# A change to a kernel

A Trainium2 kernel in raw Bass. Each change is traced through the code before it is run; then its result is given, and at the end why.

## The inputs

From the reference program:

~~~python
D_MODEL = 1024
BATCH = 1
SEQ = 128
DEPTH = 4
DEC_BATCH = 1
DEC_SEQ = 512
PAST_LEN = 128
GRID_W = 64
N_MIXERS = 3
N_HEADS = 16
N_KV_HEADS = 4
HEAD_DIM = D_MODEL // N_HEADS
Q_PER_KV = N_HEADS // N_KV_HEADS
QKV_DIM = (N_HEADS + 2 * N_KV_HEADS) * HEAD_DIM
WINDOW = 128
BLOCK = 128
ROPE_THETA = 10000.0
POOL_WINDOWS = (2, 4, 8, 16)
N_POOL_GROUPS = 4
POOL_GROUP_DIM = D_MODEL // N_POOL_GROUPS
N_FFT_GROUPS = 4
FFT_GROUP_DIM = D_MODEL // N_FFT_GROUPS
D_FF = ((8 * D_MODEL // 3 + 127) // 128) * 128
CONV_W = 3
EPS = 1e-6
NEG_INF = -1e30
N_ATTN_LAYERS = (DEPTH + 2) // 3
N_POOL_LAYERS = (DEPTH + 1) // 3
N_FFT_LAYERS = DEPTH // 3
kernel_name = 'hybrid_diffusion_prefix_trunk_step'
_drawn_inputs = setup_inputs
def setup_inputs(seed: int = 0) -> dict:
    key = jax.random.key(seed)
    ks = jax.random.split(key, 24)
    def nrm(k, shape, scale=1.0):
        return jax.random.normal(k, shape, jnp.float32) * scale
    cache_shape = (DEC_BATCH, N_ATTN_LAYERS, PAST_LEN, N_KV_HEADS, HEAD_DIM)
    return {
        'x_prompt': nrm(ks[0], (BATCH, SEQ, D_MODEL)),
        'x_sample': nrm(ks[1], (DEC_BATCH, DEC_SEQ, D_MODEL)),
        'cache_k': nrm(ks[2], cache_shape),
        'cache_v': nrm(ks[3], cache_shape),
        'c': nrm(ks[4], (DEC_BATCH, D_MODEL)),
        'c_ctx': nrm(ks[5], (D_MODEL,)),
        'norm_mix': 1.0 + nrm(ks[6], (DEPTH, D_MODEL), 0.1),
        'norm_ffn': 1.0 + nrm(ks[7], (DEPTH, D_MODEL), 0.1),
        'ada_w': nrm(ks[8], (DEPTH, D_MODEL, 6 * D_MODEL), 0.5 * D_MODEL ** -0.5),
        'ada_b': nrm(ks[9], (DEPTH, 6 * D_MODEL), 0.02),
        'attn_w_qkv': nrm(ks[10], (N_ATTN_LAYERS, D_MODEL, QKV_DIM), D_MODEL ** -0.5),
        'attn_q_norm': 1.0 + nrm(ks[11], (N_ATTN_LAYERS, HEAD_DIM), 0.1),
        'attn_k_norm': 1.0 + nrm(ks[12], (N_ATTN_LAYERS, HEAD_DIM), 0.1),
        'attn_sink': nrm(ks[13], (N_ATTN_LAYERS, N_HEADS)),
        'attn_w_o': nrm(ks[14], (N_ATTN_LAYERS, N_HEADS * HEAD_DIM, D_MODEL), (N_HEADS * HEAD_DIM) ** -0.5),
        'pool_w': nrm(ks[15], (N_POOL_LAYERS, N_POOL_GROUPS, POOL_GROUP_DIM, POOL_GROUP_DIM), POOL_GROUP_DIM ** -0.5),
        'pool_scale': 1.0 + nrm(ks[16], (N_POOL_LAYERS, D_MODEL), 0.1),
        'fnet_w': nrm(ks[17], (N_FFT_LAYERS, D_MODEL, D_MODEL), D_MODEL ** -0.5),
        'ffn_w_in': nrm(ks[18], (DEPTH, D_MODEL, 2 * D_FF), D_MODEL ** -0.5),
        'ffn_conv_w': nrm(ks[19], (DEPTH, CONV_W, 2 * D_FF), CONV_W ** -0.5),
        'ffn_conv_b': nrm(ks[20], (DEPTH, 2 * D_FF), 0.02),
        'ffn_w_out': nrm(ks[21], (DEPTH, D_FF, D_MODEL), D_FF ** -0.5),
    }
def setup_inputs(seed=0):
    import zlib
    import numpy as np
    out = dict(_drawn_inputs(seed))
    spreads = {}
    factors = {'cache_k': 3.174, 'attn_q_norm': 8.0, 'attn_sink': 8.0, 'ffn_conv_b': 5.079}
    for name, (base, spread) in spreads.items():
        noise = np.random.default_rng([zlib.crc32(name.encode()), seed]).standard_normal(out[name].shape)
        drawn = base * np.exp(spread * noise) if base else spread * noise
        out[name] = __import__('jax').numpy.asarray(drawn.astype(out[name].dtype))
    for name, factor in factors.items():
        out[name] = (out[name] * factor).astype(out[name].dtype)
    return out
~~~

## The kernel

This version passes the check below. Parts that the changes do not touch are left out, as marked.

~~~python
from contextlib import ExitStack
import numpy as np
import concourse.bass as bass
from concourse import mybir
F32 = mybir.dt.float32
F32R = mybir.dt.float32r
ALU = mybir.AluOpType
ACT = mybir.ActivationFunctionType
P = 128
D = 1024
KT = D // P
LAT, CTX = 512, 128
LAT0, CTX0 = 1, 514
NT = 644
NH = NT // 2
DEPTH = 4
KINDS = ("attn", "pool", "fnet", "attn")
HD = 64
# ... lines 19 to 21 left out
HALF = FT // 2
# ... lines 23 to 32 left out
MIX_UNITS = {"attn": 20, "pool": 0, "fnet": 8}
FFN_UNITS = 2 * (2 * HALF + KT)
FIRST_CHUNKS = 2 * D // AW
COND_COLS = 62
ROW_COLS = 32
SH0 = NT - 2
# ... lines 39 to 44 stand in the diff
        self.eng, self.sem, self.n, self.off = eng, sem, 0, 0
    def link(self, ins):
        self.n += 1
# ... lines 48 to 54 left out
def build(nc, t):
    with ExitStack() as ctx:
        def sb(name, shape, dt=F32, stack=None):
            return (stack or ctx).enter_context(nc.sbuf_tensor(name, shape, dt))
        def sem(name):
            return ctx.enter_context(nc.semaphore(name))
        x = sb("x", [P, KT, NT])
        h_hi = sb("h_hi", [P, KT, NT], F32R)
        h_lo = sb("h_lo", [P, KT, NT], F32R)
# ... lines 64 to 69 left out
        mods = [sb(f"mods{s}", [P, 48, 2]) for s in range(2)]
        ada_bias = sb("ada_bias", [P, DEPTH, 48, 2])
        gains = sb("gains", [P, DEPTH, 2, KT, 2])
# ... lines 73 to 75 left out
        conv = sb("conv", [P, DEPTH * 2 * FT, 4])
# ... lines 77 to 85 left out
        u_pad = [sb(f"u_pad{s}", [P, NT + 2]) for s in range(2)]
        rstd = sb("rstd", [P, NT])
        rms = sb("rms", [P, 5, 2])
        inv_rms = sb("inv_rms", [P, 5, 2])
        with ExitStack() as a:
            sq = [sb(f"sq{s}", [P, NT], F32, a) for s in range(2)]
            sq_sum = sb("sq_sum", [P, NT], F32, a)
            inv_wide = sb("inv_wide", [P, 5, P], F32, a)
            sb("unused", [P, NT - 5 * P], F32, a)
            xn = [sb(f"xn{s}", [P, NT], F32, a) for s in range(2)]
        with ExitStack() as a:
            conv_out = [sb(f"conv_out{s}", [P, NT], F32, a) for s in range(2)]
            gate_act = sb("gate_act", [P, NT], F32, a)
            prod = sb("prod", [P, NT], F32, a)
            scaled = [sb(f"scaled{s}", [P, NT], F32, a) for s in range(2)]
        with ExitStack() as a:
            sb("unused_attn", [P, 4 * (NT + 4)], F32, a)
            third_prob = sb("prob2", [P, 2, 516], F32, a)
        tmp_store = sb("tmp_store", [P, 6 * (NT + 12)])
        with ExitStack() as a:
            f_hi = sb("f_hi", [P, HALF, NT], F32R, a)
            f_lo = sb("f_lo", [P, HALF, NT], F32R, a)
        with ExitStack() as a:
            qkv = sb("qkv", [P, 12, NT], F32, a)
# ... lines 110 to 120 left out
        with ExitStack() as a:
            z = [sb(f"z{s}", [P, 5 * P], F32, a) for s in range(2)]
            h_whole = sb("h_whole", [P, KT, NT], F32, a)
            sb("unused_pool", [P, 2 * HALF * NT + 16 - 10 * P - KT * NT], F32, a)
# ... lines 125 to 138 left out
        assert stage_store is not None and tmp_store is not None
        ps = ctx.enter_context(nc.psum_tensor("ps", [P, 8, 512], F32))
        INV_LAT, INV_CTX = 4, 5
# ... lines 142 to 146 left out
        x_in = sem("x_in")
        stage_in = sem("stage_in")
        raw_in = [sem(f"raw_in{s}") for s in range(2)]
# ... lines 150 to 155 stand in the diff
        sq_added = sem("sq_added")
        sum_done = sem("sum_done")
        heads_summed = sem("heads_summed")
# ... lines 159 to 168 left out
        xn_made = sem("xn_made")
        hh_made = sem("hh_made")
        hl_made = sem("hl_made")
# ... lines 172 to 199 left out
        pool_done = sem("pool_done")
        pool_taken = sem("pool_taken")
# ... lines 202 to 214 left out
        def sq_base(layer, second):
            return SQ0[layer] + (KT + (10 if KINDS[layer] == "attn" else 0) if second else 0)
        def low_base(layer, second):
            return KT * (2 * layer + second - (layer > 1 or (layer == 1 and second)))
        def rms_base(layer, second):
            return RMS0[layer] + (1 + (10 if KINDS[layer] == "attn" else 0) if second else 0)
        def last_update(layer, second, kk):
            return UNIT0[layer] + (MIX_UNITS[KINDS[layer]] if second else 0) - KT + kk
        def explicit(layer, second):
            return KINDS[layer] in ("pool", "fnet") and not second
# ... lines 225 to 231 left out
        for layer, kind in enumerate(KINDS):
# ... lines 233 to 250 left out
        TOKEN_BLOCKS = [LAT0 + P * n for n in range(LAT // P)] + [CTX0]
# ... lines 252 to 261 left out
        def _(sp):
            def load_unit(u, par, k, src):
                if not isinstance(u, int) or u >= 2:
                    sp.wait_ge(lo_made, u - 1)
                sp.dma_start(w_raw[par][:, 0:k, :], src).then_inc(raw_in[par], 16)
# ... lines 267 to 270 left out
            def load_chunk(c, par, src):
                if not isinstance(c, int) or c >= 2:
                    sp.wait_ge(ada_mm, c - 1)
                sp.dma_start(ada_w[par][:], src).then_inc(ada_in[par], 16)
# ... lines 275 to 295 left out
            for layer, kind in enumerate(KINDS):
                u0 = UNIT0[layer]
                if layer and kind != "pool":
                    load_units(u0, 2)
                    sp.wait_ge(unit_done, u0)
# ... lines 301 to 324 left out
                for half in range(2):
                    ub = u0 + MIX_UNITS[kind] + half * (2 * HALF + KT)
# ... lines 327 to 332 left out
                    with sp.Fori(0, HALF // 2) as i:
                        for n in range(4):
                            load_unit(i * 4 + (ub + n), n % 2, KT, looped(t["w_in"], KT, i * 4 + (up_row + n)))
                            if n % 2 and layer + 1 < DEPTH:
                                if kind == "pool":
# ... lines 338 to 340 left out
                    load_units(ub + 2 * HALF - 2, 2)
                    if layer + 1 < DEPTH:
                        for c in range(c0 + HALF - 1, c0 + HALF + 1):
                            load_chunk(c, c % 2, chunk_rows(c))
                    with sp.Fori(0, KT // 2) as i:
                        for n in range(2):
                            load_unit(i * 2 + (ub + 2 * HALF + n), n, HALF,
                                      looped(t["w_out"], HALF, i * 2 + ((2 * layer + half) * KT + n)))
                    if half and layer + 1 < DEPTH and KINDS[layer + 1] == "pool":
                        sp.wait_ge(ada_mm, NCH * (layer + 2))
                        sp.dma_start(ada_w[0][:], t["w_pool"]).then_inc(w_pool_in, 16)
            for o in range(KT):
                wait_taken(sp, UNIT0[DEPTH] - KT + o)
# ... lines 354 to 356 left out
        def _(pool):
# ... lines 358 to 365 left out
            for hx in (h_hi, h_lo):
                for a0, n in PADS:
                    pool.memset(hx[:, :, a0:a0 + n].bitcast(F32), 0.0).then_inc(setup_done, 1)
            for layer in range(DEPTH):
                for second in (False, True):
# ... lines 371 to 376 left out
                    if KINDS[layer] == "attn" and not second:
# ... lines 378 to 381 left out
                        for w in range(w0, w0 + 40):
# ... lines 383 to 388 left out
                                pool.wait_ge(t_done, 2 * (w - 2))
                            pool.tensor_copy(prob[w % 3][:, :, end:end + 1].rearrange("p h c -> p (h c)"),
# ... lines 391 to 402 stand in the diff
                    b_hi, b_lo = rhs(kk)
                    for n, (w, b) in enumerate(((w_hi, b_hi), (w_hi, b_lo), (w_lo, b_hi))):
                        for hf in range(2):
# ... lines 406 to 412 stand in the diff
                return f_hi[:, kk, :], f_lo[:, kk, :]
            def unit_pair(u, layer, second):
                def tile(s, kk):
                    if kk == 0:
                        pe.wait_ge(lo_made, u + s + 1)
                        if u:
                            wait_taken(pe, u - 2 + s)
                    pe.wait_ge(hl_made, low_base(layer, second) + kk + 1)
                    for n, (w, b) in enumerate(((w_hi, h_hi), (w_hi, h_lo), (w_lo, h_hi))):
                        for hf in range(2):
                            mm = pe.matmul(ps[:, 2 * s + hf, 0:NH], w[s][:, kk, :],
                                           b[:, kk, hf * NH:(hf + 1) * NH],
                                           start=(kk == 0 and n == 0), stop=(kk == KT - 1 and n == 2))
                    if kk == KT - 1:
                        mm.then_inc(unit_done, 1)
                together = 5
                for kk in range(together):
                    tile(0, kk)
                    tile(1, kk)
                sum_squares(layer, second)
                for s in range(2):
                    for kk in range(together, KT):
                        tile(s, kk)
                        if (s, kk) == (1, 5):
                            turn_back(rms_base(layer, second))
            def block_sums(src, sel, cols):
                for tb in range(5):
                    at = TOKEN_BLOCKS[tb]
                    c0 = SUMS.start + 2 * tb
                    mm = pe.matmul(ps[:, INV_CTX, c0:c0 + cols], src[:, at:at + P], sel, start=True, stop=True)
                return mm
            def turn_back(r):
                pe.wait_ge(inv_made, r + 1)
                for tb in range(5):
                    out = ps[:, INV_LAT, tb * P:(tb + 1) * P] if tb < 4 else ps[:, INV_CTX, 0:P]
                    mm = pe.transpose(out, inv_wide[:, tb, :], ident[:])
                mm.then_inc(inv_turned, 1)
            def sum_squares(layer, second):
                m = 2 * layer + second
                pe.wait_ge(sq_added, (KT - 1) * (m + 1))
                if m:
                    pe.wait_ge(rstd_made, m)
                if second and KINDS[layer] == "attn":
                    pe.wait_ge(ol_made, 40 * (layer // 3 + 1))
                block_sums(sq_sum, ones[:], 1).then_inc(sum_done, 1)
# ... lines 458 to 464 left out
            def turn_heads(layer, i):
                turn_back(RMS0[layer] + 1 + i)
            def chunk_turn(c):
                return c // 2 if c < 2 else c // 2 - (FIRST_CHUNKS - 2) // 2
            def ada_multiply(batch, b, par, turn, out=ADA_APART):
# ... lines 470 to 472 left out
                else:
                    weights = ada_w[par]
                    pe.wait_ge(ada_in[par], turn * 16 + 16)
# ... lines 476 to 479 left out
                for r in range(2):
                    for j in range(4):
                        mm = pe.matmul(out[0][32 * j:32 * j + 32, :],
# ... lines 483 to 485 left out
                mm.then_inc(ada_mm, 1)
            def ada_turn(batch, out=ADA_APART):
                pe.wait_ge(ada_row, batch + 1)
                for n in range(CT):
                    mm = pe.matmul(out[1][:, n * ROW_COLS:(n + 1) * ROW_COLS], ada_rows[:, n * P:(n + 1) * P],
                                   pick[:], start=True, stop=True)
                mm.then_inc(ada_col, 1)
# ... lines 493 to 499 left out
            for layer, kind in enumerate(KINDS):
                u0 = UNIT0[layer]
                if explicit(layer, False):
                    sum_squares(layer, False)
# ... lines 504 to 510 stand in the diff
                        if n >= 3:
                            turn_heads(layer, n - 3)
                    sum_heads(layer, 9)
                    for v in range(2):
                        if v or a:
                            pe.wait_ge(v_ready, 2 * a + v)
                        for tb in range(5):
                            at = TOKEN_BLOCKS[tb]
                            mm = pe.transpose(ps[:, 6 + tb // 4, (tb % 4) * P:(tb % 4 + 1) * P],
                                              qkv[:, V0 + v, at:at + P], ident[:])
                        mm.then_inc(v_turned, 1)
# ... lines 522 to 526 left out
                    def scores(w):
# ... lines 528 to 532 left out
                        for hd in range(2):
# ... lines 534 to 538 left out
                            mm = pe.matmul(out[:, lo:hi], q, qkv[rows, K0 + ga, first:first + hi - lo],
                                           start=True, stop=True)
                            if nb < 4:
                                mm = pe.matmul(out[:, 384:512], q, ck[rows, ga, :], start=True, stop=True)
                            mm.then_inc(s_done, 1)
                    def turn(w):
                        nb, _ = WORK[w - w0]
                        for hd in range(2):
# ... lines 547 to 551 left out
                            for b in BLOCKS[nb]:
                                mm = pe.transpose(ps[:, 4 + hd, b * P:(b + 1) * P],
                                                  prob[w % 3][:, hd, b * P:(b + 1) * P], ident[:])
                            mm.then_inc(t_done, 1)
                    def values(w):
# ... lines 557 to 561 left out
                        for b in BLOCKS[nb]:
                            for hd in range(2):
                                kv = slice(HD * (2 * ga + hd), HD * (2 * ga + hd + 1))
                                v = cv[:, kv] if b == 3 else v_tok[:, nb - 1 + b, kv]
                                mm = pe.matmul(out_bank(layer, w)[HD * hd:HD * hd + HD, :], v,
                                               probT[w % 2][hd][:, b * P:(b + 1) * P],
                                               start=(b == BLOCKS[nb][0]), stop=(b == BLOCKS[nb][-1]))
                        mm.then_inc(o_done, 1)
                    scores(w0)
                    for w in range(w0, w0 + 42):
# ... lines 572 to 578 left out
                        if c is not None:
                            ada_multiply(1, c - FIRST_CHUNKS, c % 2, chunk_turn(c), ADA_SHARED)
                        if layer == 0 and w == 36:
# ... lines 582 to 588 stand in the diff
                        pe.wait_ge(w_pool_in, 16)
                        pe.wait_ge(hh_made, KT * 2 * layer + 2 * g + 2)
                        pe.wait_ge(rstd_made, 2 * layer + 1)
                        if n >= 2:
                            pe.wait_ge(z_made, n - 1)
                        for tb in range(5):
                            at = TOKEN_BLOCKS[tb]
                            for kk in range(2):
                                mm = pe.matmul(ps[:, 4 + 2 * par + tb // 4, (tb % 4) * P:(tb % 4 + 1) * P],
                                               h_whole[:, 2 * g + kk, at:at + P], ada_w[0][:, n, kk * P:(kk + 1) * P],
                                               start=(kk == 0), stop=(kk == 1))
                        mm.then_inc(z_done, 1)
                    def pooling(n):
                        par, g = n % 2, n // 2
                        pe.wait_ge(pool_in, 16)
                        pe.wait_ge(z_made, n + 1)
                        if n < 2:
                            wait_taken(pe, u0 - 2 + n)
                        else:
                            pe.wait_ge(pool_taken, n - 1)
                        for tb in range(5):
                            t0, t1 = POOL_SPAN[tb] if tb < 4 else (0, CTX)
                            mm = pe.matmul(ps[:, 2 * par + tb // 4, t0:t1], z[par][:, tb * P:(tb + 1) * P],
                                           pool_tab[:, g, POOL_AT[tb]:POOL_AT[tb] + t1 - t0],
                                           start=(tb in (0, 4)), stop=(tb in (3, 4)), skip_group_check=True)
                        mm.then_inc(pool_done, 1)
# ... lines 615 to 619 left out
                else:
                    pe.wait_ge(tabl_made, 2)
                    for g in range(4):
                        for tb in range(5):
                            e = 7 * g + tb
                            if tb == 0:
                                pe.wait_ge(hl_made, low_base(layer, False) + 2 * g + 2)
# ... lines 627 to 633 left out
                            at = TOKEN_BLOCKS[tb]
                            for kk in range(2):
                                for n, (hx, tab) in enumerate(((h_hi, tab_hi), (h_hi, tab_lo), (h_lo, tab_hi))):
                                    mm = pe.matmul(ps[:, 4 + tb % 4, :], hx[:, 2 * g + kk, at:at + P],
                                                   tab[:, kk, :], start=(kk == 0 and n == 0),
                                                   stop=(kk == 1 and n == 2))
                            mm.then_inc(ft_mm, 1)
# ... lines 641 to 644 left out
                        for c in range(2):
# ... lines 646 to 656 left out
                            for part in range(2):
                                col = part * 256 + c * P
                                mm = pe.matmul(ps[:, 2 * c + 1, 0:CTX], ab_ctx[:, col:col + P],
                                               ctx_tab[:, part * P:part * P + P], start=(part == 0),
                                               stop=(part == 1))
# ... lines 662 to 675 stand in the diff
                    batch = 2 + 2 * layer + half
                    if not last:
                        ada_multiply(batch, 0, 0, chunk_turn(c0))
                    if last:
                        with pe.Fori(0, HALF // 2) as i:
                            for n in range(4):
                                u = ub + 2 + n
                                unit(i * 4 + u, n % 2, KT, h_tiles, None, i * 2 + u // 2)
                    else:
                        for n in range(2, 2 * HALF):
                            unit(ub + n, n % 2, KT, h_tiles, None, (ub + n) // 2)
# ... lines 687 to 693 left out
                    unit(ub + 2 * HALF, 0, HALF, f_tiles, gated, (ub + 2 * HALF) // 2)
                    if not last:
                        ada_turn(batch)
                    unit(ub + 2 * HALF + 1, 1, HALF, f_tiles, None, (ub + 2 * HALF) // 2)
                    with pe.Fori(0, KT // 2 - 1) as i:
                        for n in range(2):
                            u = i * 2 + (ub + 2 * HALF + 2 + n)
                            unit(u, n, HALF, f_tiles, None, i + (ub + 2 * HALF + 2) // 2)
        @block.scalar
        def _(act):
            def split_hi(u, par, k, turn):
                if not isinstance(u, int) or u >= 2:
                    act.wait_ge(unit_done, u - 1)
                act.wait_ge(raw_in[par], turn * 16 + 16)
                act.activation(w_hi[par][:, 0:k, :], w_raw[par][:, 0:k, :], ACT.Copy).then_inc(hi_made, 1)
# ... lines 709 to 711 left out
            def square_free(layer, second, kk):
# ... lines 713 to 718 left out
                elif m:
                    act.wait_ge(sq_added, (KT - 1) * m)
                    if second and KINDS[layer] == "attn":
# ... lines 722 to 725 left out
            def square_tile(layer, second, kk):
                if layer == 0 and not second:
                    act.wait_ge(x_in, 16)
                elif KINDS[layer] == "pool" and second:
                    act.wait_ge(pool_taken, kk + 1)
# ... lines 731 to 741 left out
            def gained(layer, second, tiles):
                m = 2 * layer + second
                shift = 24 if second else 0
# ... lines 745 to 751 stand in the diff
                    op.then_inc(hh_made, 1)
            def norm(layer, second, first=0):
                m = 2 * layer + second
                if not explicit(layer, second):
                    gained(layer, second, range(first, KT))
                root(rms_base(layer, second), sum_done, m + 1, 1.0 / D, 1)
            def shifted(layer, tiles):
                md = mods[layer % 2]
                for kk in tiles:
                    act.wait_ge(xn_made, KT * (layer - 1) + kk + 1)
                    for at, n, cnd in STREAMS:
                        dst = h_whole if KINDS[layer] == "pool" else h_hi
                        op = act.activation(dst[:, kk, at:at + n], xn[kk % 2][:, at:at + n], ACT.Identity,
                                            bias=md[:, kk, cnd:cnd + 1])
                    op.then_inc(hh_made, 1)
            def high_tables(rows):
                for n in rows:
                    act.wait_ge(tab_in[0 if n < 4 else 1], 16)
                    act.activation(tab_hi[:, n, :], tab_raw[:, (n + 6) % 10, :], ACT.Copy).then_inc(tabh_made, 1)
# ... lines 771 to 774 left out
                square_tile(0, False, kk)
                if kk >= KT - 2:
                    split_hi(kk - KT + 2, kk - KT + 2, units[0][0], 0)
# ... lines 778 to 784 stand in the diff
                        i = n - K0
                        if i >= 1:
                            root(RMS0[layer] + i, heads_summed, 10 * a + i, 1.0 / HD, 2)
                        split_next(u0 + n)
                        wait_taken(act, u0 + n)
# ... lines 790 to 793 left out
                        for at, nn, cnd in JOINED:
                            src, bias = scaled[n % 2][:, at:at + nn], scaled[n % 2][:, SH0 + cnd:SH0 + cnd + 1]
                            if i >= 0:
                                op = act.activation(sq[i % 2][:, at:at + nn], src, ACT.Square, bias=bias)
                                if cnd:
                                    op.then_inc(sq_made, 1)
                            op = act.activation(qkv[:, n, at:at + nn], src, ACT.Identity, bias=bias)
# ... lines 801 to 814 left out
                    def turned(w):
# ... lines 816 to 819 left out
                        for hd in range(2):
                            act.wait_ge(t_done, 2 * w + hd + 1)
                            act.activation(probT[w % 2][hd][:, b0:b1], ps[:, 4 + hd, b0:b1],
                                           ACT.Copy).then_inc(pt_made, 1)
                    def out_hi(w):
                        nb, tile = WORK[w - w0]
                        act.wait_ge(o_done, w + 1)
                        act.activation(h_hi[:, tile, TOKEN_BLOCKS[nb]:TOKEN_BLOCKS[nb] + P],
                                       out_bank(layer, w), ACT.Copy).then_inc(oh_made, 1)
# ... lines 829 to 835 left out
                if kind == "pool":
                    shifted(layer, range(4))
                    for g in range(4):
                        for n in (2 * g, 2 * g + 1):
# ... lines 840 to 842 left out
                            act.activation(z[n % 2][:], z_product(n % 2), ACT.Copy).then_inc(z_made, 1)
                        if g < 2:
# ... lines 845 to 851 stand in the diff
                    act.wait_ge(tabl_made, 10)
                    for g in range(4):
                        for tb in range(5):
                            act.wait_ge(ft_mm, 7 * g + tb + 1)
                            act.activation(ab_hi[:, tb, :] if tb < 4 else ab_ctx[:], ps[:, 4 + tb % 4, :],
                                           ACT.Copy).then_inc(fth_made, 1)
                        for c in range(2):
                            act.wait_ge(ft_mm, 7 * g + 5 + c + 1)
                            act.activation(h_hi[:, 2 * g + c, LAT0:LAT0 + LAT], ps[:, 2 * c, :], ACT.Copy)
                            act.activation(h_hi[:, 2 * g + c, CTX0:CTX0 + CTX], ps[:, 2 * c + 1, 0:CTX],
                                           ACT.Copy).then_inc(fth_made, 1)
                        if g < 2:
                            shifted(layer, (2 * g + 4, 2 * g + 5))
# ... lines 865 to 875 stand in the diff
                    act.wait_ge(taken[par], half_u + 1)
                    act.wait_ge(conv_done, v + 1)
                    act.wait_ge(prod_made, pair + 1)
                    for at, n, cnd in STREAMS:
                        op = act.activation(u_pad[par][:, at + 1:at + 1 + n], scaled[par][:, at:at + n],
                                            ACT.Identity, bias=scaled[par][:, SH0 + cnd:SH0 + cnd + 1])
# ... lines 882 to 884 left out
                    act.activation(conv_out[par][:], u_pad[par][:, 1:NT + 1], ACT.Identity,
# ... lines 886 to 888 left out
                    if par == 0:
                        act.wait_ge(conv_done, v + 3)
                        act.activation(gate_act[:], conv_out[0][:], ACT.Silu).then_inc(silu_made, 1)
                for half in range(2):
                    ub = u0 + MIX_UNITS[kind] + half * (2 * HALF + KT)
                    v0 = (2 * layer + half) * 2 * HALF
                    with act.Fori(0, HALF // 2) as i:
                        for n in range(4):
                            up_step(i * 4 + (ub + n), n % 2, i * 2 + (ub + n) // 2,
                                    i * 2 + (v0 + n) // 2, i * 4 + (v0 + n), KT)
                    for n in range(2 * HALF - 2, 2 * HALF):
                        up_step(ub + n, n % 2, (ub + n) // 2, (v0 + n) // 2, v0 + n, HALF)
                    ud = ub + 2 * HALF
                    if half == 0 or layer + 1 == DEPTH:
# ... lines 903 to 907 left out
                    else:
# ... lines 909 to 911 left out
                        with act.Fori(0, KT // 2 - 2) as i:
                            for n in range(2):
                                act.wait_ge(taken[n], i + (ud + 2) // 2 + 1)
                                act.wait_ge(sq_added, i * 2 + ((KT - 1) * 2 * (layer + 1) + n))
                                split_hi(i * 2 + (ud + n + 4), n, HALF, i + (ud + 4) // 2)
                                act.activation(sq[n][:], x[:, bass.ds(i * 2 + (2 + n), 1), :].rearrange(
# ... lines 918 to 924 stand in the diff
                    act.wait_ge(unit_done, UNIT0[layer + 1])
                    high_tables(range(4))
        @block.vector
        def _(dve):
            own = Chain(dve, dve_own)
            def split_lo(u, par, k):
                dve.wait_ge(hi_made, u + 1)
                dve.tensor_tensor(w_lo[par][:, 0:k, :], w_raw[par][:, 0:k, :], w_hi[par][:, 0:k, :].bitcast(F32),
                                  ALU.subtract).then_inc(lo_made, 1)
# ... lines 934 to 941 left out
            def ada_add(batch, layer, c0, n_chunks, out=ADA_APART):
# ... lines 943 to 945 left out
                dve.tensor_tensor(mods[layer % 2][:, tiles, :].rearrange("p (b n) c -> p b n c", n=CT), cols,
# ... lines 947 to 957 left out
            def gain(layer, second):
                m = 2 * layer + second
                md = mods[layer % 2]
                dve.wait_ge(ada_done, m + 1 if layer == 0 else 2 * layer + 1 + second)
                sc = 32 if second else 8
                dve.scalar_tensor_tensor(gain_now[:], md[:, sc:sc + KT, :], 1.0,
                                         gains[:, layer, int(second), :, :], ALU.add, ALU.mult).then_inc(gain_made, 1)
                dve.wait_ge(gain_made, m + 1)
                if KINDS[layer] == "pool" and not second:
                    own.link(dve.tensor_tensor(pool_gate[:], md[:, 16:16 + KT, :], pool_scale[:], ALU.mult))
            def gained_low(layer, second, tiles):
                m = 2 * layer + second
# ... lines 970 to 978 stand in the diff
                                                      h_hi[:, kk, at:at + n].bitcast(F32),
                                                      ALU.mult, ALU.subtract)
                    op.then_inc(hl_made, 1)
            def norm(layer, second, first=0):
                m = 2 * layer + second
                r = rms_base(layer, second)
                if first == 0:
                    gain(layer, second)
                if m == 0:
                    dve.wait_ge(x_in, 16)
                if not explicit(layer, second):
                    gained_low(layer, second, range(first, KT))
                invert(r, 1)
                dve.wait_ge(inv_turned, r + 1)
                dve.tensor_copy(rstd[:, LAT0:LAT0 + LAT], ps[:, INV_LAT, :])
                dve.tensor_copy(rstd[:, CTX0:CTX0 + CTX], ps[:, INV_CTX, 0:CTX]).then_inc(rstd_made, 1)
                dve.wait_ge(rstd_made, m + 1)
            def normed_tiles(layer, tiles):
                base, md = KT * 2 * layer, mods[layer % 2]
                for kk in tiles:
                    if kk >= 2:
                        if KINDS[layer] == "pool":
                            dve.wait_ge(hh_made, base + kk - 1)
                        else:
                            dve.wait_ge(hl_made, low_base(layer, False) + kk - 1)
                    for at, n, cnd in STREAMS:
                        op = dve.scalar_tensor_tensor(xn[kk % 2][:, at:at + n], x[:, kk, at:at + n],
                                                      gain_now[:, kk, cnd:cnd + 1], rstd[:, at:at + n],
                                                      ALU.mult, ALU.mult)
                    op.then_inc(xn_made, 1)
                if KINDS[layer] == "pool":
                    return
                for kk in tiles:
                    dve.wait_ge(hh_made, base + kk + 1)
                    dve.wait_ge(xn_made, KT * (layer - 1) + kk + 1)
                    for at, n, cnd in STREAMS:
                        op = dve.scalar_tensor_tensor(h_lo[:, kk, at:at + n], xn[kk % 2][:, at:at + n],
                                                      md[:, kk, cnd:cnd + 1],
                                                      h_hi[:, kk, at:at + n].bitcast(F32), ALU.add, ALU.subtract)
                    op.then_inc(hl_made, 1)
            def rescale(u, par):
                dve.wait_ge(unit_done, u + 1)
                dve.tensor_tensor(halves(scaled[par][:]), product(par), halves(rstd[:]),
                                  ALU.mult).then_inc(taken[par], 1)
            def update(u, par, o, gate):
                dve.wait_ge(unit_done, u + 1)
                for at, n, bank, col, cnd in ((1, NH - 1, 0, 1, 0), (NH, LAT + 1 - NH, 1, 0, 0),
                                              (CTX0, CTX, 1, CTX0 - NH, 1)):
                    if isinstance(o, int):
                        xt, gt = x[:, o, at:at + n], gate[:, o, cnd:cnd + 1]
                    else:
                        xt = x[:, bass.ds(o, 1), at:at + n].rearrange("p a n -> p (a n)")
                        gt = gate[:, bass.ds(o, 1), cnd]
                    op = dve.scalar_tensor_tensor(xt, ps[:, 2 * par + bank, col:col + n], gt, xt,
                                                  ALU.mult, ALU.add)
                op.then_inc(taken[par], 1)
# ... lines 1035 to 1041 left out
            for layer, kind in enumerate(KINDS):
                u0 = UNIT0[layer]
                def split_tables(rows):
                    for n in rows:
                        dve.wait_ge(tabh_made, n + 1)
                        dve.tensor_tensor(tab_lo[:, n, :], tab_raw[:, (n + 6) % 10, :], tab_hi[:, n, :].bitcast(F32),
# ... lines 1048 to 1054 stand in the diff
                if kind == "fnet":
                    split_tables(range(4, 10))
                gate = pool_gate if kind == "pool" else mods[layer % 2][:, 16:16 + KT, :]
                if kind == "attn":
# ... lines 1059 to 1077 left out
                    for n in range(12):
# ... lines 1079 to 1082 left out
                        rescale(u0 + n, n % 2)
                        split_next(u0 + n)
# ... lines 1085 to 1121 left out
                    def out_lo(w):
# ... lines 1123 to 1125 left out
                        dve.tensor_tensor(h_lo[:, tile, cols], out_bank(layer, w),
                                          h_hi[:, tile, cols].bitcast(F32), ALU.subtract).then_inc(ol_made, 1)
# ... lines 1128 to 1135 left out
                            ada_copy(1, NCH, ADA_SHARED)
                        if layer == 0 and w == 37:
                            ada_add(1, 0, FIRST_CHUNKS, NCH - FIRST_CHUNKS, ADA_SHARED)
# ... lines 1139 to 1149 stand in the diff
                        for g in range(4):
                            for tb in range(4):
                                dve.wait_ge(fth_made, 7 * g + tb + 1)
                                dve.tensor_tensor(ab_lo[:, tb, :], ps[:, 4 + tb % 4, :],
                                                  ab_hi[:, tb, :].bitcast(F32), ALU.subtract).then_inc(ftl_made, 1)
                            for c in range(2):
                                dve.wait_ge(fth_made, 7 * g + 5 + c + 1)
                                for at, n, cnd in STREAMS:
                                    op = dve.tensor_tensor(h_lo[:, 2 * g + c, at:at + n],
                                                           ps[:, 2 * c + cnd, 0:n],
                                                           h_hi[:, 2 * g + c, at:at + n].bitcast(F32), ALU.subtract)
                                op.then_inc(ftl_made, 1)
# ... lines 1162 to 1177 stand in the diff
                                    op = dve.scalar_tensor_tensor(x[:, n, at:at + m], ps[:, 2 * (n % 2) + cnd, 0:m],
# ... lines 1179 to 1185 stand in the diff
                    dve.wait_ge(out_sent, 32 * (layer // 3 + 1))
                def up_step(u, par, v, pair, tile, k_next, batch=None):
                    isint = isinstance(v, int)
                    cw = (lambda n: conv[:, v, n:n + 1]) if isint else (lambda n: conv[:, bass.ds(v, 1), n])
                    rescale(u, par)
                    split_lo(u + 2, par, k_next)
                    dve.wait_ge(conv_init, v + 1)
                    own.link(dve.scalar_tensor_tensor(conv_out[par][:], u_pad[par][:, 0:NT], cw(0),
                                                      conv_out[par][:], ALU.mult, ALU.add))
                    dve.scalar_tensor_tensor(conv_out[par][:], u_pad[par][:, 2:NT + 2], cw(2), conv_out[par][:],
                                             ALU.mult, ALU.add).then_inc(conv_done, 1)
                    if par == 1:
# ... lines 1198 to 1207 left out
                        dve.tensor_tensor(fl, prod[:], fh.bitcast(F32), ALU.subtract).then_inc(fl_made, 1)
                        if batch is not None:
                            ada_copy(batch, (batch + 1) * (NCH // 2))
                for half in range(2):
                    ub = u0 + MIX_UNITS[kind] + half * (2 * HALF + KT)
                    v0 = (2 * layer + half) * 2 * HALF
                    batch = 2 + 2 * layer + half
                    with dve.Fori(0, HALF // 2) as i:
                        own.enter(i, 6)
                        for n in range(4):
                            up_step(i * 4 + (ub + n), n % 2, i * 4 + (v0 + n), i * 2 + (v0 + n) // 2,
                                    i * 2 + n // 2, KT)
                    own.leave(HALF // 2)
                    for n in range(2 * HALF - 2, 2 * HALF):
                        up_step(ub + n, n % 2, v0 + n, (v0 + n) // 2, n // 2, HALF, None if last else batch)
                    ud = ub + 2 * HALF
# ... lines 1224 to 1228 left out
                    with dve.Fori(0, KT // 2 - 2) as i:
                        for n in range(2):
                            update(i * 2 + (ud + 2 + n), n, i * 2 + (2 + n), gate)
# ... lines 1232 to 1242 stand in the diff
    p = np.arange(P)
    tok = np.arange(LAT)
    d = p % HD
# ... lines 1246 to 1282 left out
def lay_out(i):
    def token_columns(lat, ctx_rows):
        out = np.zeros((P, KT, NT), np.float32)
        for rows, at in ((lat, LAT0), (ctx_rows, CTX0)):
            out[:, :, at:at + len(rows)] = rows.T.reshape(KT, P, len(rows)).transpose(1, 0, 2)
# ... lines 1288 to 1347 left out
~~~

## The check

Each version is built for the chip and then run in the instruction-level simulator with its race detector on. The run must end, and the outputs must be finite and agree with the reference within bounds. A version can fail by a data race, a semaphore race, a deadlock, NaN or inf, wrong values, a read of memory that it has not written, or a refusal by the build. The simulator fills memory that was never written with NaN and refuses most reads of bytes that still belong to an earlier tile. The race detector takes semaphore waits and drains, with what follows from them, as order. Queue order serves between TensorE's matmuls and transposes, except in the row-tile case below; on another engine it does not order a compute instruction's write after an earlier compute instruction's read, whatever the distance. It also counts as data races, when nothing orders them, two engines on one PSUM bank and 32-partition quadrant, reads included; two matmuls from different row tiles of one tiling mode into one bank and quadrant; and two Pool instructions in which different Q7 cores both read or both write the same 16 partitions, the cores being counted from each operand's start partition. A wait on an engine's compute instruction covers its earlier compute instructions. Most reads of SBUF or PSUM bytes last written under another tensor's name are refused, padding included.

## Change 1, to the kernel above

~~~diff
--- before.py
+++ after.py
@@ -39,6 +39,7 @@
 UNIT0 = [sum(MIX_UNITS[k] + FFN_UNITS for k in KINDS[:i]) for i in range(DEPTH + 1)]
 SQ0 = [sum(2 * KT + (10 if k == "attn" else 0) for k in KINDS[:i]) for i in range(DEPTH)]
 RMS0 = [sum(2 + (10 if k == "attn" else 0) for k in KINDS[:i]) for i in range(DEPTH)]
+HFREE0 = [(KT - 1) * sum(k != "pool" for k in KINDS[:i]) for i in range(DEPTH)]
 STREAMS = ((LAT0, LAT, 0), (CTX0, CTX, 1))
 class Chain:
     def __init__(self, eng, sem):
@@ -150,6 +151,7 @@
         hi_made = sem("hi_made")
         lo_made = sem("lo_made")
         unit_done = sem("unit_done")
+        h_free = sem("h_free")
         taken = [sem(f"taken{s}") for s in range(2)]
         setup_done = sem("setup_done")
         sq_made = sem("sq_made")
@@ -391,12 +393,12 @@
                                              sink_col[:, a, head:head + 5:4]).then_inc(sink_put, 1)
         @block.tensor
         def _(pe):
-            def unit(u, par, k, rhs, ready=None, prior=None, middle=None):
+            def unit(u, par, k, rhs, ready=None, prior=None, middle=None, at=None, frees=False):
                 pe.wait_ge(lo_made, u + 1)
                 if prior is None or not isinstance(prior, int) or prior > 0:
                     pe.wait_ge(taken[par], prior)
                 for kk in range(k):
-                    if middle and kk == k // 2:
+                    if middle and kk == (k // 2 if at is None else at):
                         middle()
                     if ready:
                         ready(kk)
@@ -406,7 +408,14 @@
                             mm = pe.matmul(ps[:, 2 * par + hf, 0:NH], w[par][:, kk, :],
                                            b[:, hf * NH:(hf + 1) * NH],
                                            start=(kk == 0 and n == 0), stop=(kk == k - 1 and n == 2))
+                    if frees and kk < k - 1:
+                        mm.then_inc(h_free, 1)
                 mm.then_inc(unit_done, 1)
+            def first_units(u, layer, second):
+                def made(kk):
+                    pe.wait_ge(hl_made, low_base(layer, second) + kk + 1)
+                unit(u, 0, KT, h_tiles, made, u // 2, lambda: sum_squares(layer, second), 6)
+                unit(u + 1, 1, KT, h_tiles, None, u // 2, lambda: turn_back(rms_base(layer, second)), 3)
             def h_tiles(kk):
                 return h_hi[:, kk, :], h_lo[:, kk, :]
             def f_tiles(kk):
@@ -504,7 +513,10 @@
                     turn_back(rms_base(layer, False))
                 if kind == "attn":
                     a = layer // 3
-                    unit_pair(u0, layer, False)
+                    if layer:
+                        first_units(u0, layer, False)
+                    else:
+                        unit_pair(u0, layer, False)
                     for n in range(2, 12):
                         unit(u0 + n, n % 2, KT, h_tiles, None, (u0 + n) // 2,
                              (lambda: sum_heads(layer, n - 3)) if n >= 3 else None)
@@ -582,7 +594,7 @@
                             ada_turn(1, ADA_SHARED)
                     pe.wait_ge(ol_made, 40 * (a + 1))
                     for n in range(12, 20):
-                        unit(u0 + n, n % 2, KT, h_tiles, None, (u0 + n) // 2)
+                        unit(u0 + n, n % 2, KT, h_tiles, None, (u0 + n) // 2, frees=(n == 19))
                 elif kind == "pool":
                     def group_product(n):
                         par, g = n % 2, n // 2
@@ -662,14 +674,14 @@
                             mm.then_inc(ft_mm, 1)
                     pe.wait_ge(ftl_made, 24)
                     for n in range(KT):
-                        unit(u0 + n, n % 2, KT, h_tiles, None, (u0 + n) // 2)
+                        unit(u0 + n, n % 2, KT, h_tiles, None, (u0 + n) // 2, frees=(n == KT - 1))
                 last = layer + 1 == DEPTH
                 for half in range(2):
                     ub = u0 + MIX_UNITS[kind] + half * (2 * HALF + KT)
                     c0 = NCH * (layer + 1) + half * NCH // 2
                     fl0 = (2 * layer + half) * HALF
                     if half == 0:
-                        unit_pair(ub, layer, True)
+                        first_units(ub, layer, True)
                     else:
                         unit(ub, 0, KT, h_tiles, None, ub // 2)
                         unit(ub + 1, 1, KT, h_tiles, None, ub // 2)
@@ -745,7 +757,12 @@
                 for kk in tiles:
                     if kk == 0:
                         act.wait_ge(gain_made, m + 1)
-                        act.activation(h_hi[:, :, SH0:NT], mods[layer % 2][:, shift:shift + KT, :], ACT.Copy)
+                    if second and KINDS[layer] != "pool":
+                        if kk < KT - 1:
+                            act.wait_ge(h_free, HFREE0[layer] + kk + 1)
+                        else:
+                            act.wait_ge(unit_done, UNIT0[layer] + MIX_UNITS[KINDS[layer]])
+                    act.activation(h_hi[:, kk, SH0:NT], mods[layer % 2][:, shift + kk, :], ACT.Copy)
                     for at, n, cnd in STREAMS:
                         op = act.activation(h_hi[:, kk, at:at + n], x[:, kk, at:at + n], ACT.Identity,
                                             scale=gain_now[:, kk, cnd:cnd + 1])
@@ -778,7 +795,7 @@
             act.wait_ge(const_in, 16 * len(CONSTS))
             for layer, kind in enumerate(KINDS):
                 u0 = UNIT0[layer]
-                norm(layer, False, 1 if layer and not explicit(layer, False) else 0)
+                norm(layer, False, KT - 1 if layer and not explicit(layer, False) else 0)
                 if kind == "attn":
                     a = layer // 3
                     for n in range(12):
@@ -845,7 +862,9 @@
                             shifted(layer, (2 * g + 4, 2 * g + 5))
                         for n in (2 * g, 2 * g + 1):
                             square_tile(layer, True, n)
-                    norm(layer, True)
+                        if g:
+                            gained(layer, True, (2 * g - 2, 2 * g - 1))
+                    norm(layer, True, KT - 2)
                 if kind == "fnet":
                     shifted(layer, range(4))
                     high_tables(range(4, 10))
@@ -865,11 +884,10 @@
                 if kind != "pool":
                     for n in range(KT):
                         if n == KT - 1:
-                            act.wait_ge(unit_done, u0 + MIX_UNITS[kind])
-                            gained(layer, True, (0,))
+                            gained(layer, True, range(KT - 1))
                         split_next(u0 + MIX_UNITS[kind] - KT + n)
                         square_tile(layer, True, n)
-                    norm(layer, True, 1)
+                    norm(layer, True, KT - 1)
                 def up_step(u, par, half_u, pair, v, k_next):
                     isint = isinstance(v, int)
                     split_hi(u + 2, par, k_next, half_u + 1)
@@ -918,7 +936,7 @@
                                     "p a n -> p (a n)"), ACT.Square).then_inc(sq_made, 1)
                         for n in range(KT - 2, KT):
                             if n == KT - 1 and not explicit(layer + 1, False):
-                                gained(layer + 1, False, (0,))
+                                gained(layer + 1, False, range(KT - 1))
                             split_next(ud + n)
                             square_tile(layer + 1, False, n)
                 if layer + 1 < DEPTH and KINDS[layer + 1] == "fnet":
@@ -970,9 +988,8 @@
                 shift = 24 if second else 0
                 for kk in tiles:
                     dve.wait_ge(hh_made, KT * m + kk + 1)
-                    if kk == 0:
-                        dve.tensor_tensor(h_lo[:, :, SH0:NT], mods[layer % 2][:, shift:shift + KT, :],
-                                          h_hi[:, :, SH0:NT].bitcast(F32), ALU.subtract)
+                    dve.tensor_tensor(h_lo[:, kk, SH0:NT], mods[layer % 2][:, shift + kk, :],
+                                      h_hi[:, kk, SH0:NT].bitcast(F32), ALU.subtract)
                     for at, n, cnd in STREAMS:
                         op = dve.scalar_tensor_tensor(h_lo[:, kk, at:at + n], x[:, kk, at:at + n],
                                                       gain_now[:, kk, cnd:cnd + 1],
@@ -1048,7 +1065,7 @@
                                           ALU.subtract).then_inc(tabl_made, 1)
                 if kind == "fnet":
                     split_tables(range(4))
-                norm(layer, False, 1 if layer and not explicit(layer, False) else 0)
+                norm(layer, False, KT - 1 if layer and not explicit(layer, False) else 0)
                 if kind in ("pool", "fnet"):
                     normed_tiles(layer, (0, 1))
                     normed_tiles(layer, (2, 3))
@@ -1139,11 +1156,11 @@
                     if layer == 0:
                         dve.wait_ge(ada_done, 2)
                     for n in range(12, 20):
+                        if n == 18:
+                            gain(layer, True)
                         if n == 19:
-                            gain(layer, True)
+                            gained_low(layer, True, range(KT - 1))
                         update(u0 + n, n % 2, n - 12, gate)
-                        if n == 19:
-                            gained_low(layer, True, (0,))
                         split_next(u0 + n)
                 else:
                     if kind == "fnet":
@@ -1162,16 +1179,21 @@
                             if g < 2:
                                 normed_tiles(layer, (2 * g + 4, 2 * g + 5))
                         for n in range(KT):
+                            if n == KT - 2:
+                                gain(layer, True)
                             if n == KT - 1:
-                                gain(layer, True)
+                                gained_low(layer, True, range(KT - 1))
                             update(u0 + n, n % 2, n, gate)
-                            if n == KT - 1:
-                                gained_low(layer, True, (0,))
                             split_next(u0 + n)
                     else:
                         for g in range(4):
                             if g < 2:
                                 normed_tiles(layer, (2 * g + 4, 2 * g + 5))
+                            if g == 1:
+                                dve.wait_ge(xn_made, KT * layer)
+                                gain(layer, True)
+                            if g >= 2:
+                                gained_low(layer, True, (2 * g - 4, 2 * g - 3))
                             for n in (2 * g, 2 * g + 1):
                                 dve.wait_ge(pool_done, n + 1)
                                 for at, m, cnd in STREAMS:
@@ -1179,7 +1201,8 @@
                                                                   gate[:, n, cnd:cnd + 1], x[:, n, at:at + m],
                                                                   ALU.mult, ALU.add)
                                 op.then_inc(pool_taken, 1)
-                norm(layer, True, 0 if kind == "pool" else 1)
+                        gained_low(layer, True, (KT - 4, KT - 3))
+                norm(layer, True, KT - 2 if kind == "pool" else KT - 1)
                 gate = mods[layer % 2][:, 40:40 + KT, :]
                 last = layer + 1 == DEPTH
                 if kind == "attn":
@@ -1232,11 +1255,11 @@
                             split_lo(i * 2 + (ud + 4 + n), n, HALF)
                     early = half and not last and not explicit(layer + 1, False)
                     for n in range(KT - 2, KT):
+                        if early and n == KT - 2:
+                            gain(layer + 1, False)
                         if early and n == KT - 1:
-                            gain(layer + 1, False)
+                            gained_low(layer + 1, False, range(KT - 1))
                         update(ud + n, n % 2, n, gate)
-                        if early and n == KT - 1:
-                            gained_low(layer + 1, False, (0,))
                         split_next(ud + n)
 def shape_constants():
     f = np.float32
~~~

### Trace

1. The hunks in the diff's order.
   - `HFREE0` and the semaphore `h_free`: a count of seven per non-pool layer.
   - PE `unit` gains `at` and `frees`. With `frees`, the last matmul of tiles 0..6 increments `h_free`.
   - `first_units` replaces `unit_pair` for attention layers after layer 0 and for every FFN's first half. It uses banks 0,1 and then 2,3.
   - Unit 19 of attention and unit 7 of fnet get `frees`.
   - ACT `gained`: the SH0 columns are copied per tile. For non-pool second norms it waits on `h_free`, or on `unit_done` for tile 7.
   - ACT norms start at tile 7 (pool at 6). The pool loop calls `gained` for tile pairs from g = 1.
   - ACT early calls cover `range(KT - 1)`.
   - DVE `gained_low`: the SH0 columns per tile. `gain` moves to update KT-2, and `gained_low` of seven tiles goes before the last update.
   - DVE pool branch: `gain` at g = 1, `gained_low` of tiles 0,1 at g = 2, of 2,3 at g = 3, of 4,5 after the loop. The norm does 6,7.

2. `h_free` counts. `HFREE0` is [0, 7, 7, 14]. Unit 19 of layer 0 gives 1..7, unit 7 of layer 2 gives 8..14, unit 19 of layer 3 gives 15..21. ACT in layer 3 tile 0 waits for 15, and in tile 6 for 21. Tile 7 waits for `unit_done` at `UNIT0[layer] + MIX_UNITS[...]`, the completion of that same unit. A single producer increments it and the waits are cumulative, so the counts agree.

3. Can h_hi or h_lo of tile kk be overwritten while unit 19 still reads it? The increment sits on the tile's last matmul, (w_lo, b_hi, hf = 1), and the Trainium skill's tensor-engine page says matmuls complete in program order, so earlier readers, unit 18 included, are finished. DVE's h_lo write waits for `hh_made`, which follows ACT's `h_free` wait. Closed.

4. Can the new order on DVE deadlock? Attention layer 0: at n = 18 DVE runs `gain`, `update(u0+18)` and `split_next`. At n = 19 it runs `gained_low` of tiles 0..6, waiting `hh_made` up to KT*1 + 7 = 15, before `update(u0+19)`.
   ACT reaches `gained` at its n = 7 after `square_tile` of tile 6, which needs only update 18. It needs `gain_made`, already raised, and `h_free` 1..7 from unit 19. Unit 19 needs its weights, split two units earlier, and `taken` of unit 17. Nothing there needs update 19. The same order holds in the down projection, where h_hi has no reader left after the up units. No cycle.

5. `gain_now` is rewritten at n = 18. Its earlier readers were the first norm's `gained`, whose tiles fed the QKV units that completed long before. In the pool layer, `dve.wait_ge(xn_made, KT * layer)` is 8 for layer 1 and covers all eight `normed_tiles`, so the rewrite at g = 1 follows the last read.

6. `first_units` against `unit_pair`: the slot waits. The old tile waited `wait_taken(pe, u - 2 + s)`; the new unit waits `taken[par]` for u // 2. With even u the number of earlier units in that parity is u // 2, so the values match. `sum_squares` before tile 6 of the first unit needs squares and `sq_added`; `turn_back` before tile 3 of the second needs `inv_made`. DVE inverts after `gained_low` of tile 7, which waits ACT's `gained`, not the PE unit under way. No cycle there either.

7. The pool layer is where `first_units` starts with banks last used by something other than a unit. `pooling(n)` writes banks 2*par and 2*par + 1: n = 6 writes banks 0,1 and n = 7 writes 2,3. DVE reads them in the pool update and raises `pool_taken`. The first FFN unit, par 0, writes banks 0,1. Which wait holds it until the read of product 6?
   - `taken[0]` at u // 2 counts `rescale` and `update` only. `MIX_UNITS["pool"]` is 0, so this is met by layer 0's units.
   - `lo_made` at u + 1: layer 0's down loop ends with `split_next(ud + 6)`, two ahead, which is unit u0 of layer 1. Met before the pool layer.
   - `made(0)` waits `hl_made` at `low_base(1, True) + 1`.

8. When is that `hl_made` value reached? Before the change `norm(layer, True, 0)` ran after the whole g loop, so the value implied all eight pool updates. Now DVE raises it in g = 2 by `gained_low(layer, True, (0, 1))`, before updates 4 and 5, with updates 6 and 7 in g = 3. ACT feeds it: `gained` of tiles 0,1 follows `square_tile` of 2 and 3, needing `pool_taken` 4 only. So the wait no longer implies `pool_taken` 7.

9. By hand on PE: `pooling(6)` waits `pool_taken` 5, and `pooling(7)` waits `pool_taken` 6, meaning updates 0..5. Then `unit(ub, 0, ...)`: kk = 0 has its three waits met, and `middle` comes only at kk = 6. Its matmul with start=True goes to `ps[:, 0, 0:NH]`. DVE's update 6, which reads `ps[:, 0, ...]` and `ps[:, 1, ...]`, is ordered after `pooling(6)` but before nothing on PE until tile 4's `made`, since `gained_low` of 4,5 follows update 7. Tiles 0..3 of the unit are therefore unordered with that read.
   Lines 615 to 619 of the PE pool branch are left out; the printed waits hold nothing that closes this, and the old code had no need of such a wait there.

10. Banks 2,3 hold product 7. The second unit starts after the first unit's tile 7, whose `made(7)` needs `hl_made` + 8, raised in `norm` after update 7. Closed for those banks; only banks 0,1 are exposed. On the other side, ACT's early h_hi writes in the pool layer meet no reader, since the mixing reads `h_whole`.

11. Weighing: the counts, the deadlock candidates and `gain_now` close. The pool layer leaves a TensorE write into banks 0,1 with no order against the VectorE read of the same bytes. The Trainium skill's PSUM page makes same bank and quadrant accesses by two engines a collision, and overwritten products would be wrong too. The detector would meet this in layer 1, before any output is compared. The forecast is a data race on PSUM banks 0,1 between the first FFN unit and pool update 6.

Verdict before the run: it fails with a data race (chance of passing: 8 in 100).

### Result

The version failed with a data race.

~~~text
PsumBankConflict: PSUM bank conflict (core 0): DVE READ(ps) and the earlier PE WRITE(ps) both use PSUM bank 0, partitions 0-31, and nothing orders them: the earlier instruction is PE instruction #5413 and engine DVE is only synchronized with PE instructions through #5399.
Prior Instruction I-6986 :  PE Matmult out=[dt.float32@ps_set:[[4096, 128], [1, 322]]] in=[dt.float32r@h_lo_set+644:[[5152, 128], [1, 322]], dt.float32r@w_hi0_set+128:[[1408, 128], [1, 128]]] start_tensor_calc=False stop_tensor_calc=False tile_size=(128, 128) tile_position=(0, 0) 
Current Instruction I-22516 : DVE TensorScalarPtr wait:S[pool_done]>=7 out=[dt.float32@x_set+3865:[[5152, 128], [1, 512]]] in=[dt.float32@ps_set:[[4096, 128], [1, 512]], dt.float32@pool_gate_set+12:[[16, 128], [1, 1]], dt.float32@x_set+3865:[[5152, 128], [1, 512]]] op0=AluOpType.mult reverse0=False op1=AluOpType.add reverse1=False apply_transpose=False is_tensor_scalar_addr=False is_scalar_tensor_tensor=True is_tensor_tensor_scan=False negate_second_output=False 
~~~

## Trying a fix

Steps 7 to 9 found this fault: PE #5413 is a tile of the first FFN unit in bank 0, and the DVE read waiting `pool_done` >= 7 is pool update 6. A repair must make `first_units` wait for `pool_taken` 7; banks 2,3 are held by `made(7)`.

~~~diff
--- before.py
+++ after.py
@@ -682,4 +682,6 @@
                     fl0 = (2 * layer + half) * HALF
                     if half == 0:
+                        if kind == "pool":
+                            pe.wait_ge(pool_taken, KT - 1)
                         first_units(ub, layer, True)
                     else:
~~~

The seventh `pool_taken` increment comes from update 6, so its completion covers the reads of banks 0 and 1 before the first unit starts. Update 6 needs `pooling(6)` and `gained_low` of tiles 2,3, whose ACT side needs only `pool_taken` 6, so no cycle appears. There is one pool layer, so the count needs no offset. The remaining risk is a later fault in layers 2 or 3, which the first stop hid. Chance of passing: 85 in 100.

The patched version passed the check.

The run confirms that the wait removes the race and that no later fault stops the simulator; the patched version was not run on a chip. It cures the fault: seven is the least count that covers update 6, and the unit may still begin beside update 7. The try's "must" is too strict: the waits of `first_units` would also have sufficed if DVE had called `gained_low` of tiles 0,1 and of tiles 2,3 only after update 6. The try's claim that no cycle appears rests in part on left-out lines of the PE and ACT pool branches; the patched run ended, which bears it out.

## Why change 1 failed

The rule, from the Trainium skill's PSUM page, is that TensorE and VectorE on one bank and quadrant at once collide. A chip could return wrong reads, and an earlier unit matmul could overwrite product 6. Before the change the `hl_made` wait in `unit_pair` protected banks 0 and 1: `norm(layer, True, 0)` followed the whole g loop, so the first tile's wait also stood for every pool update.

The trace in hindsight. The forecast was right, by the true cause. Steps 7 to 9 decided it; step 9 named update 6 against tiles 0 to 3, and the message shows tile 1. Step 7 has one slip: layer 0's down loop ends with `split_next(ud + 7)`, and the call for `ud + 6` that it names is the one before. The counts hold: `HFREE0` [0, 7, 7, 14], `hh_made` 15, `xn_made` 8, `pool_taken` 5 and 6. Step 10's closing of banks 2,3 also holds; `made(4)` already follows update 7. Step 1's "ACT norms start at tile 7" leaves out the first norm of layer 0, which still starts at tile 0. Step 5 names only `gained` as the earlier reader of `gain_now` at n = 18; `gained_low` reads it too, and its tiles also fed the QKV units. Step 6's matching of slot waits rests on the unprinted `wait_taken`, step 7's `lo_made` on the unprinted `split_next`. Step 9's open doubt about the left-out PE pool lines is settled by the failing run: nothing there orders the pair. The pass of the patched version supports the closures of steps 2 to 5 in the simulator only.

To carry over. When work that raises a semaphore is moved earlier, list every consumer that relied on it for more than its named data, here a PSUM bank still being read, and recount what the wait now implies.
